# A change to a kernel

A Trainium2 kernel in raw Bass. Each change is traced through the code before it is run; then its result is given, and at the end why.

## The inputs

From the reference program:

~~~python
D_MODEL = 1024
BATCH = 1
SEQ = 128
DEPTH = 2
DEC_BATCH = 1
DEC_SEQ = 256
PAST_LEN = 128
GRID_W = 64
N_EVEN = (DEPTH + 1) // 2
N_ODD = DEPTH // 2
EPS = 1e-6
GN_EPS = 64e-5
ROPE_BASE = 10000.0
Q_BLOCK = 128
H_A = 4
DK_A = 64
DV_A = 128
ALPHA_RANK = 16
GATE_NORM = 16.0
CHUNK = 64
H_B = 8
N_B = 64
W_LORA = 64
A_LORA = 64
G_LORA = 128
H_C = 8
Q_RANK = 256
KV_RANK = 128
NOPE_C = 64
ROPE_C = 32
DV_C = 64
H_D = 4
DH_D = 64
DV_D = 128
N_EXPERTS = 16
N_GROUPS = 4
EXPERTS_PER_GROUP = N_EXPERTS // N_GROUPS
TOP_K = 2
D_FF_EXPERT = 512
MIX_WIDTH = H_A * DV_A + H_B * N_B
EVEN_SPLITS = (H_A * DK_A, H_A * DK_A, H_A * DV_A, H_A * DV_A, 2 * ALPHA_RANK,
               H_B * N_B, H_B * N_B, H_B * N_B, 2 * W_LORA, 2 * A_LORA, G_LORA)
ODD_SPLITS = (Q_RANK, KV_RANK, ROPE_C, H_D * 2 * DH_D, H_D * 2 * DH_D, H_D * DV_D)
EVEN_COLS = sum(EVEN_SPLITS)
ODD_COLS = sum(ODD_SPLITS)
kernel_name = 'hybrid_diffusion_prefix_trunk_step'
~~~

The reference program's inputs, by name, type and shape:

~~~text
x_prompt: float32 [1, 128, 1024]
x_sample: float32 [1, 256, 1024]
state_gla: float32 [1, 1, 2, 4, 64, 128]
state_rwkv: float32 [1, 1, 2, 8, 64, 64]
cache_mla_ckv: float32 [1, 1, 128, 128]
cache_mla_krope: float32 [1, 1, 128, 32]
cache_diff_k: float32 [1, 1, 4, 2, 128, 64]
cache_diff_v: float32 [1, 1, 4, 128, 128]
c: float32 [1, 1024]
c_ctx: float32 [1024]
norm_g: float32 [2, 2, 1024]
w_mod: float32 [2, 1024, 6144]
b_mod: float32 [2, 6144]
ev_w_in: float32 [1, 1024, 3488]
gla_a_up: float32 [1, 2, 16, 256]
gla_a_b: float32 [1, 2, 256]
gla_o_g: float32 [1, 128]
rw_w0: float32 [1, 2, 512]
rw_w2: float32 [1, 2, 64, 512]
rw_a0: float32 [1, 2, 512]
rw_a2: float32 [1, 2, 64, 512]
rw_g2: float32 [1, 128, 512]
rw_kk: float32 [1, 512]
rw_ka: float32 [1, 512]
rw_rk: float32 [1, 8, 64]
rw_gn_g: float32 [1, 512]
rw_gn_b: float32 [1, 512]
ev_w_out: float32 [1, 1024, 1024]
od_w_in: float32 [1, 1024, 1952]
mla_qa_g: float32 [1, 256]
mla_q_up: float32 [1, 256, 768]
mla_kva_g: float32 [1, 128]
mla_kv_up: float32 [1, 128, 1024]
mla_qn_g: float32 [1, 96]
mla_kn_g: float32 [1, 96]
diff_qn_g: float32 [1, 64]
diff_kn_g: float32 [1, 64]
diff_lam: float32 [1, 4, 64]
diff_subln_g: float32 [1, 128]
od_w_out: float32 [1, 1024, 1024]
moe_w_router: float32 [1024, 16]
moe_b_router: float32 [16]
moe_w_gate: float32 [2, 16, 1024, 512]
moe_w_up: float32 [2, 16, 1024, 512]
moe_w_down: float32 [2, 16, 512, 1024]
~~~

## The kernel

This version passes the check below. Parts that the changes do not touch are left out, as marked.

~~~python
import math
from contextlib import ExitStack
import concourse.bass as bass
from concourse import mybir
F32 = mybir.dt.float32
I32 = mybir.dt.int32
ALU = mybir.AluOpType
ACT = mybir.ActivationFunctionType
AX = mybir.AxisListType
P = 128
D = 1024
KD = D // P
# ... lines 13 to 69 left out
def bc(ap, axis, n):
    a = ap.unsqueeze(axis)
    shape = list(a.shape)
    shape[axis] = n
    return a.broadcast_to(shape)
def build(nc, io, known):
    seen = {}
    count = {"pe": 0, "act": 0, "dve": 0, "pool": 0}
    with ExitStack() as ctx:
# ... lines 79 to 87 left out
        def tick(engine, *name):
            count[engine] += 1
            if name:
                seen[name] = (engine, count[engine])
            return sem(engine), 1
        def when(*name):
            engine, value = known.get(name, ("pe", 1)) if known is not None else ("pe", 1)
            if known and name not in known:
                raise KeyError(name)
            return sem(engine), value
# ... lines 98 to 105 left out
        PB = ctx.enter_context(nc.psum_tensor("PB", [P, 8, 512], F32))
# ... lines 107 to 115 left out
        small = sb("small", 256)
# ... lines 117 to 203 left out
        vC = take(4 * 512).rearrange("p (k h n) -> p k h n", k=4, h=8)
        dqT = take(4 * NTOK).rearrange("p (h n) -> p h n", h=4)
        dkT = take(4 * 512).rearrange("p (h n) -> p h n", h=4)
        hd = take(768)
        hd2 = take(768)
        qup = u0.rearrange("p (k n) -> p k n", k=2)
        prob = take(2 * 384).rearrange("p (b n) -> p b n", b=2)
        probT = take(2 * 384).rearrange("p (b k n) -> p b k n", b=2, k=3)
        hds = [hd, prob.rearrange("p b n -> p (b n)")]
        hqs = [hd2, probT.rearrange("p b k n -> p (b k n)")]
# ... lines 214 to 219 stand in the diff
        slots_x = take(3 * CHUNK)
        xb = take(2 * D).rearrange("p (b d) -> p b d", b=2)
        xT = take(2 * KD * CAP).rearrange("p (b n) -> p b n", b=2)
        sil = take(2 * FS).rearrange("p (b n) -> p b n", b=2)
        hid = take(2 * FS).rearrange("p (b n) -> p b n", b=2)
        hidT = take(2 * KF * CAP).rearrange("p (b n) -> p b n", b=2)
        yb = take(2 * YS).rearrange("p (b d) -> p b d", b=2)
        cmoe = take(NMOE)
        route_w = take(1920)
        mask = small[:, 176:224]
# ... lines 230 to 246 left out
        for g in range(2):
            for n in range(7):
                stream += [("mix", MIX_EIN + n, ("ein", g, n))]
# ... lines 250 to 252 left out
        stream += [("mix", MIX_EOUT + n, ("outp", 0, n)) for n in range(2)]
        first, three = len(stream), EARLY_MODS + 7
        stream += [("mod", ln, ("modr", *ln)) for ln in mods_gap]
        stream += [("mix", MIX_OIN + n, ("oin", n)) for n in range(4)]
        stream += [("mod", ln, ("modr", *ln)) for ln in mods_units.values()]
        stream += [("mix", MIX_OOUT + n, ("outp", 1, n)) for n in range(2)]
# ... lines 259 to 283 left out
        per = [sum(1 for n in stream[:first] if where[n[2]] == m) for m in range(SLOTS)]
# ... lines 285 to 376 left out
        def _(pool):
# ... lines 378 to 398 left out
            def level_blocks(g, n, q, v, lvl):
# ... lines 400 to 409 left out
                if v == 1:
# ... lines 411 to 413 left out
                    nc.gpsimd.tensor_tensor(XT, bc(C("eye"), 1, 4), XT, ALU.subtract).then_inc(*tick("pool", "XT", *w, 0))
# ... lines 415 to 516 left out
        def _(pe):
            reader = [None] * 8
            def claim(b, *name):
                if reader[b] is not None:
                    pe.wait_ge(*when(*reader[b]))
                reader[b] = name
            def mm(out, lhsT, rhs, start=True, stop=True, **k):
                return nc.tensor.matmul(out, lhsT, rhs, start=start, stop=stop, **k)
            def tp(out, in_, n=P):
                return nc.tensor.transpose(out, in_, ident[0:n, 0:n])
# ... lines 527 to 529 left out
            def mod_rows(l, n, h, bank):
                w = slot[where[("modr", l, n)]]
                if h == 0:
                    chunk_landed("modr", l, n)
                    claim(bank, "mrow", l, n)
                for j in range(4):
                    ins = mm(PB[32 * j:32 * j + 32, bank, :], scTv[:, 4 * h + j, :], w[:, 4 * h + j, :], h == 0, h == 1)
                if h == 1:
                    ins.then_inc(*tick("pe", "modr", l, n))
            def mod_columns(l, n, bank, b, at=0):
                pe.wait_ge(*when("mrow", l, n))
                if at == 0:
                    claim(bank, "modT", l, n)
                reader[bank] = ("modT", l, n)
                for j in range(4):
                    ins = mm(PB[:, bank, at + 2 * j:at + 2 * j + 2], mrow[:, b, 128 * j:128 * j + 128], C("fold"))
                ins.then_inc(*tick("pe", "modp", l, n))
# ... lines 547 to 611 left out
            def scores(l, t):
                for b in range(2):
                    pe.wait_ge(*when("hT", l, 1, t, b))
                if t == order[l][0]:
                    claim(5, "scores", l)
                for k in range(KD):
                    ins = mm(PB[:, 5, 16 * t:16 * t + 16], hTv[:, k, t * P:(t + 1) * P], wrout[:, 16 * k:16 * k + 16],
                             k == 0, k == KD - 1)
                ins.then_inc(*tick("pe", "rt", l, t))
# ... lines 621 to 718 left out
            def prep(g, n, part, banks):
# ... lines 720 to 723 left out
                if part == 0:
                    pe.wait_ge(*when("loT", g, i))
                    for m, (w, bank) in enumerate(((w2, banks[0]), (a2, banks[1]))):
                        claim(bank, ("lw", "aa")[m], *u)
                        row = BIAS + 2 * m + d
                        mm(PB[:, bank, :], ident[:, row:row + 1].broadcast_to([P, P]), aup, True, False)
# ... lines 730 to 737 left out
            def turns(g, n):
# ... lines 739 to 742 left out
                for j in range(4):
                    claim(TURN[j], "TT", g, n, j)
                    for a in range(4):
                        ins = tp(PB[:, TURN[j], 128 * a:128 * a + 128], k[:, a, 128 * j:128 * j + 128])
# ... lines 747 to 780 left out
            def levels(g, n, last):
                i, d = units[g][n]
                def between(q):
                    if q == 0:
# ... lines 785 to 792 left out
                        for h in range(2):
                            mod_rows(*mods_unit[g, n], h, 2)
                    if q == 1:
                        totals(g, n)
                    if q == 2:
                        mod_columns(*mods_unit[g, n], 3, 0)
# ... lines 799 to 894 left out
            def mixed_T(name, src, t, l):
                pe.wait_ge(*when(*name))
                for b in range(2):
                    claim(6 + b, "mT", l, t, b)
                    for k in range(4):
                        ins = tp(PB[:, 6 + b, 128 * k:128 * k + 128], src(4 * b + k))
                    ins.then_inc(*tick("pe", "mixT", l, t, b))
            def router(l):
                for t in range(TILES):
                    for b in range(2):
                        claim(2 * t + b, "htok_c", l, t, b)
                        for k in range(4):
                            ins = tp(PB[:, 2 * t + b, 128 * k:128 * k + 128], hTv[:, 4 * b + k, t * P:(t + 1) * P])
# ... lines 908 to 930 left out
            def rows_T(L, i, c, b):
# ... lines 932 to 935 left out
                for k in range(KD):
                    ins = tp(PB[:, k // 4, CAP * (k % 4):CAP * (k % 4) + CAP], xb[0:CAP, b, 128 * k:128 * k + 128], CAP)
# ... lines 938 to 962 left out
            def hidden_T(L, i, c, b, cap, ahead):
                pe.wait_ge(*steps_of(L, "hid", i, c))
                pe.wait_ge(*steps_of(L, "xT_a", i, c + ahead))
                if cap == CAP:
                    for k in range(SETS):
                        tp(PB[:, 0, CAP * k:CAP * k + CAP], hid[0:CAP, b, 128 * k:128 * k + 128], CAP)
# ... lines 969 to 971 left out
                else:
                    for k in range(2):
                        ins = tp(PB[:, 0, 128 * k:128 * k + 128], hid[:, b, 128 * k:128 * k + 128])
# ... lines 975 to 988 left out
            def experts(l):
# ... lines 990 to 1028 left out
                if l == 0:
                    for m, ln in enumerate(mods_gap + [None]):
                        if ln:
                            for h in range(2):
                                mod_rows(*ln, h, 2 + m % 2)
                        if m:
                            mod_columns(*mods_gap[m - 1], 4 + (m - 1) % 2, (m - 1) % 2)
                pe.wait_ge(*when("y_all", l))
            def latents_T():
                for t in range(TILES):
                    pe.wait_ge(*when("ocn", t))
                    claim(4 + t % 2, "cqT", t)
                    for k in range(2):
                        tp(PB[:, 4 + t % 2, 128 * k:128 * k + 128], O[:, t, OCQ + 128 * k:OCQ + 128 * k + 128])
                    ins = tp(PB[:, 4 + t % 2, 256:384], O[:, t, OCKV:OCKV + 128])
# ... lines 1044 to 1046 left out
                tp(PB[:, 5, 0:128], cckv).then_inc(*tick("pe", "cT", 3))
# ... lines 1048 to 1059 left out
            def heads_T(n):
                pe.wait_ge(*when("heads", n))
                for b in range(2):
                    claim(4 + b, "headsT", n, b)
                    for h in range(4):
                        ins = tp(PB[0:96, 4 + b, 128 * h:128 * h + 128],
                                 hds[n % 2][:, 96 * (4 * b + h):96 * (4 * b + h) + 96])
                    ins.then_inc(*tick("pe", "heads_p", n, b))
            def pairs_T(out, t, src):
                b = 6 if out == "dqT" else 7
                claim(b, out, t)
                for h in range(4):
                    ins = tp(PB[:, b, 128 * h:128 * h + 128], src(h))
                ins.then_inc(*tick("pe", out + "_p", t))
            def odd_mixed_T(t):
                mixed_T(("omix1", t), lambda k: mix[t % 2][:, 128 * k:128 * k + 128], t, 1)
            def attend():
                units = [(t, m) for t in range(TILES) for m in range(16)]
                def operands(u):
                    t, m = units[u]
                    ks = [0] if t == 0 else [1, 2, 3]
                    if m < 8:
                        q, kk = hTv[0:96, m, t * P:(t + 1) * P], kT[0:96, m, 128 * ks[0]:128 * ks[0] + 128 * len(ks)]
                        vs = [vC[:, k, m, :] for k in ks]
                    else:
                        h, r = (m - 8) // 2, 64 * (m % 2)
                        q = dqT[r:r + 64, h, t * P:(t + 1) * P]
                        kk = dkT[r:r + 64, h, 128 * ks[0]:128 * ks[0] + 128 * len(ks)]
                        vt = [O[:, 0, OVD:ODD], cdv.rearrange("p h n -> p (h n)"), O[:, 1, OVD:ODD], O[:, 2, OVD:ODD]]
                        vs = [vt[k][:, 128 * h:128 * h + 128] for k in ks]
                    return q, kk, vs, len(ks)
                def scores(u):
                    q, kk, vs, n = operands(u)
                    claim(SCORES[u % 4], "prob", u)
                    mm(PB[:, SCORES[u % 4], 0:128 * n], q, kk).then_inc(*tick("pe", "sc", u))
                def turn(u):
                    n = operands(u)[3]
                    pe.wait_ge(*when("prob", u))
                    claim(2 + u % 2, "probT", u)
                    for k in range(n):
                        ins = tp(PB[:, 2 + u % 2, 128 * k:128 * k + 128], prob[:, u % 2, 128 * k:128 * k + 128])
                    ins.then_inc(*tick("pe", "pT", u))
                def values(u):
                    vs = operands(u)[2]
                    pe.wait_ge(*when("probT", u))
                    claim(4 + u % 2, "ov", u)
                    w = 64 if units[u][1] < 8 else 128
                    for k, v in enumerate(vs):
                        ins = mm(PB[:, 4 + u % 2, 0:w], probT[:, u % 2, k, :], v, k == 0, k == len(vs) - 1)
# ... lines 1109 to 1122 stand in the diff
                            mod_rows(*mods_units[u], h, 5)
                    if u - 2 in mods_units:
                        mod_columns(*mods_units[u - 2], 5, 0)
                    if u in (19, 35):
                        odd_mixed_T(u // 16 - 1)
                values(47)
            pe.wait_ge(*when("scT"))
            for n in range(EARLY_MODS):
                for h in range(2):
                    mod_rows(0, n, h, n % 2)
                if n == 1:
                    pe.wait_ge(sem("ld_const"), 16)
                if n:
                    mod_columns(0, n - 1, 2 + (n - 1) % 2, (n - 1) % 2)
                if n == 1:
                    norm(0, 0, (0,))
            mod_columns(0, EARLY_MODS - 1, 2 + (EARLY_MODS - 1) % 2, (EARLY_MODS - 1) % 2)
            for g, tiles in enumerate(((0,), (1, 2))):
# ... lines 1141 to 1163 left out
                def mods_beside(n):
                    columns = {1: 4, 2: 4, 3: 7}
                    if n in columns:
                        for ln in mods_chunk[n - 1]:
                            mod_columns(*ln, columns[n], mods_ein.index(ln) % 2)
                    for ln in mods_chunk.get(n, ()):
                        for h in range(2):
                            mod_rows(*ln, h, 5)
# ... lines 1172 to 1200 left out
            for l in range(2):
# ... lines 1202 to 1209 left out
                scores(l, order[l][2])
# ... lines 1211 to 1214 left out
        def _(act):
            def step(ins, *name):
                ins.then_inc(*tick("act", *name))
                act.wait_ge(sem("act"), count["act"])
            def fn(out, in_, f, *name, **k):
                step(nc.scalar.activation(out, in_, f, **k), *name)
# ... lines 1221 to 1224 left out
            def copies(name, tiles, chunks, width, dst, after=None):
                bank = 0
                for n in range(chunks):
                    ncol = min(512, width - 512 * n)
                    for i in range(len(tiles)):
                        if bank % 2 == 0:
                            act.wait_ge(*when(*name, "p", n, i))
                            fn(dst[:, i, 512 * n:512 * n + ncol], PB[:, bank % 4, 0:ncol], ACT.Copy, *name, "evac", n, i)
# ... lines 1233 to 1240 left out
            def gate_rows(l, s):
                if l == 0 and s == 0:
                    act.wait_ge(sem("xd_zero"), 32)
                for n in range(4):
                    act.wait_ge(*when("spread", l, s, n))
                    fn(gatev[:, n // 2, s, 512 * (n % 2):512 * (n % 2) + 512], PB[:, 4 + 2 * s + n % 2, :], ACT.Copy, "gate", l, s, n)
            def squares(l, s):
                act.wait_ge(*when("norm_in", l, s))
                for t in range(TILES):
                    fn(xn[:, 0, :], xv[:, t, :], ACT.Square, "sq", l, s, t, accum_out=small[:, t:t + 1])
                root("norm", l, s)
            def modulated(l, s, tiles=range(TILES)):
                for t in tiles:
                    act.wait_ge(*when("xnT", l, s, t, 1))
                    cond = 0 if t == 0 else 1
                    for k in range(4, 8):
# ... lines 1257 to 1266 stand in the diff
                kind, j = head_items[n]
                act.wait_ge(*when("up", n))
                if n > 1:
                    act.wait_ge(*when("heads_p", n - 2, 1))
                buf = hds[n % 2]
                if kind == "q":
                    for b in range(2):
                        fn(buf[:, 384 * b:384 * b + 384], PB[:, 6 + b, 0:384], ACT.Copy, *(("raw", n) if b else ()))
                else:
                    v = buf.rearrange("p (h n) -> p h n", h=8)
                    for b in range(2):
                        src = PB[:, 6 + b, :].rearrange("p (h n) -> p h n", h=4)
                        fn(v[:, 4 * b:4 * b + 4, 0:64], src[:, :, 0:64], ACT.Copy)
                        fn(vC[:, j, 4 * b:4 * b + 4, :], src[:, :, 64:128], ACT.Copy, *(("raw", n) if b else ()))
                    kr = ckr if j == 1 else O[:, [0, None, 1, 2][j], OKR:OKR + 32]
                    fn(v[:, :, 64:96], bc(kr, 1, 8), ACT.Copy)
                fn(hqs[n % 2], buf, ACT.Square, "hsq", n)
            def oin_copy(p):
# ... lines 1285 to 1287 left out
                fn(O[:, t, 512 * n:512 * n + ncol], PB[:, p % 4, 0:ncol], ACT.Copy, "oin", "evac", n, t)
# ... lines 1289 to 1292 left out
            def heads_out(n):
                kind, j = head_items[n]
                dst = hTv if kind == "q" else kT
                for b in range(2):
                    act.wait_ge(*when("heads_p", n, b))
                    fn(dst[0:96, 4 * b:4 * b + 4, 128 * j:128 * j + 128],
                       PB[0:96, 4 + b, :].rearrange("p (k n) -> p k n", k=4), ACT.Copy, "headsT", n, b)
            def pair_out(out, t):
                act.wait_ge(*when(out + "_p", t))
                dst, b = (dqT, 6) if out == "dqT" else (dkT, 7)
                fn(dst[:, :, 128 * t:128 * t + 128], PB[:, b, :].rearrange("p (k n) -> p k n", k=4), ACT.Copy, out, t)
            def odd_prepare():
# ... lines 1305 to 1330 left out
                fn(small[:, 60:62], small[:, 60:62], ACT.Exp, "lamexp")
# ... lines 1332 to 1336 left out
            def mod_row(l, n, bank, b):
                act.wait_ge(*when("modr", l, n))
                fn(mrow[:, b, :], PB[:, bank, :], ACT.Copy, "mrow", l, n)
            def gla_rates(g, i):
# ... lines 1341 to 1344 left out
                fn(zab[:, i, :], zab[:, i, :], ACT.Exp, scale=-1.0)
                fn(zab[:, i, :], zab[:, i, :], ACT.Ln, "ln", g, i, bias=1.0)
            def gla_sums(g, n):
# ... lines 1348 to 1351 left out
                fn(tg[:, 0, :], PB[:, 7, 0:256], ACT.Exp, scale=s, bias=C("bias", 7, 1))
                fn(tg[:, 1, :], PB[:, 7, 0:256], ACT.Exp, scale=-s)
                fn(tg[:, 2, :], PB[:, 7, 256:512], ACT.Exp, "g_exp", g, n, scale=s)
            def totals(g, n):
# ... lines 1356 to 1358 left out
                fn(small[:, 16:24], PB[:, 6, 0:8], ACT.Exp, "g_dec", g, n, scale=1.0 / 16)
                if n:
                    act.wait_ge(*when("S", g, n - 1, 1))
                fn(small[:, 32:40], PB[:, 6, 16:24], ACT.Exp, "e_wc", g, n, scale=-RW / 2, bias=C("bias", 6, 1))
            def gla_turn(g, n):
# ... lines 1364 to 1366 left out
                fn(GT.rearrange("p a h n -> p (a h n)"), PB[:, 7, :], ACT.Copy, "GT", g, n)
            def prep(g, n, part, banks):
                u, k, d = (g, n), tok[n % 2], units[g][n][1]
                if part == 0:
# ... lines 1371 to 1373 left out
                    fn(tmpE[0], PB[:, banks[0], :], ACT.Tanh, "lw", *u, scale=0.5)
# ... lines 1375 to 1377 left out
                    fn(tmpE[1], PB[:, banks[1], :], ACT.Tanh, "aa", *u, scale=0.5)
                elif part == 1:
# ... lines 1380 to 1382 left out
                    fn(k[:, 0, :], PB[:, banks[0], :], ACT.Exp, "e_exc", *u, scale=-RW / 2, bias=C("bias", 3 * d, 1))
                    act.wait_ge(*when("sum_inc", *u))
                    fn(k[:, 1, :], PB[:, banks[1], :], ACT.Exp, "e_inc", *u, scale=-RW / 2, bias=C("bias", 3 * d + 2, 1))
                else:
                    act.wait_ge(*when("rates", *u))
                    fn(tmpE[1], PB[:, banks[1], :], ACT.Exp, "e_dec", *u, scale=RW / 2, bias=C("bias", 3 * d + 1, 1))
            def turns(g, n):
                for j in (0, 2):
                    act.wait_ge(*when("tT", g, n, j))
                    fn(TT[:, j, :, :].rearrange("p a n -> p (a n)"), PB[:, TURN[j], :], ACT.Copy, "TT", g, n, j)
            def set_of(ap, q):
                return ap[:, 4 * q:4 * q + 4, :].rearrange("p h n -> p (h n)")
            def levels(g, n, last):
                for v in range(1, 6):
                    for q in range(2):
                        act.wait_ge(*when("t1", g, n, q, v))
                        fn(set_of(T18, q), PB[:, q, 0:256], ACT.Copy, "T1", g, n, q, v)
                    if v == 1:
                        act.wait_ge(*when("rh", g, n))
                        fn(RH.rearrange("p h n -> p (h n)"), PB[:, 6, :], ACT.Copy, "RH", g, n, scale=-1.0)
                        gla_sums(g, n)
                        mod_row(*mods_unit[g, n], 2, 0)
# ... lines 1405 to 1419 left out
            def solve(g, n):
                for q in range(2):
                    act.wait_ge(*when("ww", g, n, q))
                    fn(set_of(WW, q), PB[:, q, 0:256], ACT.Copy, "W", g, n, q, scale=-1.0)
                act.wait_ge(*when("maps", g, n))
                fn(QT.rearrange("p h n -> p (h n)"), PB[:, 0, :], ACT.Copy, "QT", g, n)
            known_n = {"norm": TILES, "kk": 8, "oy": 8, "dd": 4}
# ... lines 1427 to 1431 left out
            def rows_copy(L, i, c, b):
                act.wait_ge(*steps_of(L, "xT_p", i, c))
                act.wait_ge(*steps_of(L, "gu", i, c - L["k"]))
                nc.scalar.activation(xT[:, b, 0:4 * CAP], PB[:, 0, 0:4 * CAP], ACT.Copy).then_inc(L["S"]["xT_a"], 1)
# ... lines 1436 to 1440 left out
            def store(L, i, c, b, row, cap):
# ... lines 1442 to 1444 left out
                nc.scalar.activation(yb[:, b, 0:n], PB[:, 6, 0:n], ACT.Copy).then_inc(L["S"]["y_a"], 1)
# ... lines 1446 to 1456 left out
            def experts(l):
                L = base_loop[l]
                rows_copy(L, None, 0, 0)
                nc.scalar.activation(xT[:, 0, 4 * CAP:8 * CAP], PB[:, 1, 0:4 * CAP], ACT.Copy).then_inc(L["S"]["xT_v"], 1)
# ... lines 1461 to 1491 left out
                fn(small[:, 254:255], small[:, 75:76], ACT.Copy, "y_all", l)
                if l == 0:
                    for m, ln in enumerate(mods_gap):
                        mod_row(*ln, 2 + m % 2, m % 2)
            def chosen(l, t):
                act.wait_ge(sem(f"combined{t}"), 32 * (l + 1))
                fn(yg[:, t, :], yg[:, t, :], ACT.Copy, "chosen0", l, t, scale=gatek[:, t:t + 1])
# ... lines 1499 to 1502 left out
            for n in range(EARLY_MODS):
                mod_row(0, n, n % 2, n % 2)
            act.wait_ge(*when("mulA", 0, 0))
            modulated(0, 0, (0,))
            for g, tiles in enumerate(((0,), (1, 2))):
# ... lines 1508 to 1512 left out
                def ahead(n):
# ... lines 1514 to 1519 left out
                    if n == 0:
                        for i in range(len(tiles)):
                            act.wait_ge(*when("ein", g, "evac", 0, i))
                            fn(E[:, i, EWL:EWL + 128], E[:, i, EWL:EWL + 128], ACT.Tanh)
                            fn(E[:, i, EGL:EGL + 128], E[:, i, EGL:EGL + 128], ACT.Tanh, "lora", g, i, scale=0.5)
                    if n == 2:
                        for i in range(len(tiles)):
                            root("kk", g, i)
# ... lines 1528 to 1533 left out
                def mods_beside(n):
                    for ln in mods_chunk.get(n, ()):
                        mod_row(*ln, 5, mods_ein.index(ln) % 2)
# ... lines 1537 to 1549 left out
                        act.dma_start(Yd[XROW:ROWS, :].rearrange("(b p) d -> p b d", p=CAP), bc(zeros[0:CAP, :], 1, NX))\
                            .then_inc(sem("xd_zero"), 16)
                end("act", f"units{g}")
            act.wait_ge(*when("gm", 1, 0))
            act.wait_ge(*when("even", 1, 1))
            fn(tmpE[1], PB[:, 4, :], ACT.Copy, "gmc", 1, 0)
            gla_root(1, 0)
            root("oy", 1, 0)
            end("act", "out_g1")
            for l in range(2):
# ... lines 1560 to 1579 stand in the diff
                    weights_T(47)
                    root("dd", 2)
                    end("act", "attend")
                gate_rows(l, 0)
                end("act", f"mixer{l}")
                for t in order[l]:
                    square(l, 1, t, "x_mid", l, t)
                    modulated(l, 1, (t,))
                act.wait_ge(*when("rt", l, order[l][2]))
                fn(small[:, 128:176], PB[:, 5, 0:48], ACT.Sigmoid, "scores", l)
                for t in range(TILES):
                    for b in range(2):
                        act.wait_ge(*when("htok_p", l, t, b))
                        fn(htok[:, t, 512 * b:512 * b + 512], PB[:, 2 * t + b, :], ACT.Copy, "htok_c", l, t, b)
# ... lines 1594 to 1608 left out
        def _(dve):
            V = nc.vector
            def step(ins, *name):
                ins.then_inc(*tick("dve", *name))
                dve.wait_ge(sem("dve"), count["dve"])
            def tt(out, a, b, op, *name):
                step(V.tensor_tensor(out, a, b, op), *name)
            def ts(out, a, s1, s2, op0, op1, *name):
                step(V.tensor_scalar(out, a, s1, s2, op0, op1) if op1 is not None else
                     V.tensor_scalar(out, a, s1, None, op0), *name)
            def stt(out, a, s, b, op0, op1, *name):
                step(V.scalar_tensor_tensor(out=out, in0=a, scalar=s, in1=b, op0=op0, op1=op1), *name)
            def cp(out, a, *name):
                step(V.tensor_copy(out, a), *name)
            def red(out, a, *name, op=ALU.add):
                step(V.tensor_reduce(out, a, AX.X, op), *name)
            def rstd(n, scale, eps, *name):
                ts(small[:, 0:n], small[:, 0:n], scale, eps, ALU.mult, ALU.add, "var", *name)
                dve.wait_ge(*when("root", *name))
                step(V.reciprocal(small[:, 0:n], small[:, 0:n]))
                return small[:, 0:n]
            def mod_chunk(l, n, bank, at=0):
                dve.wait_ge(*when("modp", l, n))
                tt(modTv[:, l, 4 * n:4 * n + 4, :], PB[:, bank, at:at + 8].rearrange("p (j c) -> p j c", c=2),
                   bc(cols[:, COL_BM + 48 * l + 4 * n:COL_BM + 48 * l + 4 * n + 4], 2, 2), ALU.add, "modT", l, n)
                for s in range(2):
                    if n == 6 * s + 3:
                        ng = bc(cols[:, COL_NG + 8 * (2 * l + s):COL_NG + 8 * (2 * l + s) + 8], 2, 2)
                        stt(mulAv[:, l, s, :, :], modTv[:, l, 24 * s + 8:24 * s + 16, :], 1.0, ng, ALU.add, ALU.mult,
                            "mulA", l, s)
# ... lines 1639 to 1643 left out
            def norm_rows(l, s, t, j):
                v = small[:, t:t + 1]
                dve.wait_ge(*when("sq", l, s, t))
                ts(v, v, 1.0 / D, EPS, ALU.mult, ALU.add, "var", "norm", l, s, t)
                dve.wait_ge(*when("root", "norm", l, s, t))
                step(V.reciprocal(v, v))
# ... lines 1650 to 1653 left out
                ts(xn[:, j % 2, :], xv[:, t, :], v, None, ALU.mult, None, "xn", l, s, t)
# ... lines 1655 to 1660 left out
            def scale_rows(l, s, t):
                if t == 2:
                    dve.wait_ge(*when("xnT", l, s, 0, 1))
                ts(xn[:, t % 2, :], xv[:, t, :], small[:, t:t + 1], None, ALU.mult, None, "xn", l, s, t)
            def modulated(l, s, tiles=range(TILES)):
                for t in tiles:
                    cond = 0 if t == 0 else 1
                    dve.wait_ge(*when("xnT", l, s, t, 0))
                    for k in range(4):
                        ts(hTv[:, k, t * P:(t + 1) * P], PB[:, 6, 128 * k:128 * k + 128],
# ... lines 1671 to 1683 left out
            def h8(ap, h=8):
                return ap.rearrange("p (h n) -> p h n", h=h)
            def lora_T(g, i):
# ... lines 1687 to 1689 left out
                ts(loT[:, i, 2, :], PB[:, 6 + i, 256:384], 0.5, 0.5, ALU.mult, ALU.add, "loT", g, i)
            def keys(g, i):
                kk, tmp = kkn[:, i, :], T18.rearrange("p h n -> p (h n)")
                tt(kk, E[:, i, EKB:EKB + 512], R(rowsE, "rw_kk"), ALU.mult)
                tt(tmp, kk, kk, ALU.mult)
                red(small[:, 0:8], h8(tmp))
                r = rstd(8, 1.0, EPS, "kk", g, i)
                tt(h8(kk), h8(kk), bc(r, 2, 64), ALU.mult)
            def bonus(g, i):
# ... lines 1699 to 1701 left out
                red(bon[:, i, :], h8(tmp))
            def gla_rates(g, i):
                dve.wait_ge(*when("ln", g, i))
                stt(LA[:, i, :], PB[:, 6 + i, :], 0.0, zab[:, i, :], ALU.min, ALU.subtract, "la", g, i)
# ... lines 1706 to 1725 left out
            def prep(g, n, part):
                i, d = units[g][n]
                u, k = (g, n), tok[n % 2]
                if part == 0:
# ... lines 1730 to 1732 left out
                    stt(k[:, 2, :], tmpE[1], 1.0, kkn[:, i, :], ALU.add, ALU.mult)
                elif part == 1:
                    stt(k[:, 3, :], tmpE[1], -1.0, R(rowsE, "rw_ka"), ALU.add, ALU.mult, "rates", *u)
                elif part == 2:
                    stt(k[:, 3, :], k[:, 3, :], 2.0, E[:, i, EKB:EKB + 512], ALU.add, ALU.mult)
# ... lines 1738 to 1750 left out
            def gram(g, n):
                d = units[g][n][1]
                tri, lvl_t = (C("tri0"), C("lvl1")) if d == 0 else (C("tri1"), C("lvl0"))
                for q in range(2):
# ... lines 1755 to 1765 left out
                    tt(X, bc(C("eye"), 1, 4), X, ALU.subtract, "X", g, n, q, 0)
            def levels(g, n, last):
                for v in range(1, 6):
                    if v == 4:
                        gla_att(g, n)
                    for q in range(2):
                        m4 = slice(4 * q, 4 * q + 4)
                        if v < 5:
                            dve.wait_ge(*when("dx", g, n, q, v))
                            tt(X8[:, m4, :], X8[:, m4, :], PB[:, q, 256:512].rearrange("p (h n) -> p h n", h=4),
                               ALU.subtract, "X", g, n, q, v)
                        dve.wait_ge(*when("dxt", g, n, q, v))
                        tt(XT8[:, m4, :], XT8[:, m4, :], PB[:, 4 + q, 0:256].rearrange("p (h n) -> p h n", h=4),
                           ALU.subtract, "XT", g, n, q, v)
                    if v == 1:
                        mod_chunk(*mods_unit[g, n], 3)
# ... lines 1782 to 1815 left out
            def gla_squares(g, i, tmp):
                o, v = oG[:, i, :], small[:, 40:44]
                tt(tmp, o, o, ALU.mult)
                red(v, h8(tmp, 4))
                ts(v, v, 1.0 / 128, EPS, ALU.mult, ALU.add, "var", "og", g, i)
            def gla_gated(g, i):
                o, v = oG[:, i, :], small[:, 40:44]
                dve.wait_ge(*when("root", "og", g, i))
                step(V.reciprocal(v, v))
                tt(h8(o, 4), h8(o, 4), bc(v, 2, 128), ALU.mult)
                dve.wait_ge(sem("ld_gain"), 48)
                tt(h8(o, 4), h8(o, 4), bc(gla_gain, 1, 4), ALU.mult)
                dve.wait_ge(*when("siluG", g, i))
                tt(o, o, E[:, i, EG:EG + 512], ALU.mult)
            def rwkv_centered(g, i, tmp):
                y = yR[:, i, :]
                red(small[:, 8:16], h8(y))
                ts(small[:, 8:16], small[:, 8:16], 1.0 / 64, None, ALU.mult, None)
                tt(h8(y), h8(y), bc(small[:, 8:16], 2, 64), ALU.subtract)
                tt(tmp, y, y, ALU.mult)
                red(small[:, 0:8], h8(tmp))
                ts(small[:, 0:8], small[:, 0:8], 1.0 / 64, GN_EPS, ALU.mult, ALU.add, "var", "oy", g, i)
            def rwkv_scaled(g, i, tmp):
                y = yR[:, i, :]
                tt(h8(tmp), h8(E[:, i, EVB:EVB + 512]), bc(bon[:, i, :], 2, 64), ALU.mult)
                dve.wait_ge(*when("root", "oy", g, i))
                step(V.reciprocal(small[:, 0:8], small[:, 0:8]))
                tt(h8(y), h8(y), bc(small[:, 0:8], 2, 64), ALU.mult)
# ... lines 1844 to 1886 left out
            def route(l):
# ... lines 1888 to 1893 left out
                cum, xbk, off, ov, rec = w(16), w(16), w(16), w(16), w(4)
# ... lines 1895 to 1902 left out
                dve.wait_ge(*when("scores", l))
# ... lines 1904 to 1908 left out
                red(rank, c1.rearrange("p (g j) -> p g j", j=4))
                ts(mask, rank, 1.5, None, ALU.is_lt, None)
                tt(sel, sel, mask, ALU.mult)
                red(gsc, v4(sel))
# ... lines 1913 to 1916 left out
                red(grank[:, 0:12], c1[:, 0:48].rearrange("p (g j) -> p g j", j=4))
                ts(grank[:, 0:12], grank[:, 0:12], 0.5, None, ALU.is_lt, None)
                tt(v4(mask), v4(mask), bc(grank[:, 0:12], 2, 4), ALU.mult, "mask", l)
                tt(gw, mask, s, ALU.mult)
                red(rec[:, 0:TILES], v16(gw))
                step(V.reciprocal(rec[:, 0:TILES], rec[:, 0:TILES]))
                tt(v16(gw), v16(gw), bc(rec[:, 0:TILES], 2, 16), ALU.mult)
# ... lines 1924 to 1926 left out
                stt(picked.rearrange("p (t e) -> p t e", e=2), place[:, :, 0:2], 1.0, v16(mask)[:, :, 0:2], ALU.add, ALU.mult)
                for e in range(2):
                    for t in range(TILES):
                        ts(hot[:, e, t, :], M("slots"), picked[:, 2 * t + e:2 * t + e + 1], None, ALU.is_equal, None,
# ... lines 1931 to 1933 left out
                red(rank, big.rearrange("p (g j) -> p g j", j=16))
                ts(f0, rank, 0.5, None, ALU.is_lt, None)
                tt(f0, f0, mask, ALU.mult)
                tt(f1, mask, f0, ALU.subtract)
# ... lines 1938 to 1941 left out
                red(rk, big16)
                ts(base, rk, float(FULL), float(CAP - SMALL), ALU.min, ALU.mult)
                stt(base, rk, float(SMALL), base, ALU.mult, ALU.add)
                ts(cap, rk, FULL - 0.5, float(CAP - SMALL), ALU.is_lt, ALU.mult)
                ts(cap, cap, float(SMALL), None, ALU.add, None)
                tt(ov, cum, cap, ALU.subtract)
                ts(xbk, ov, 0.5, None, ALU.is_ge, None)
                stt(xbk, ov, CAP + 0.5, xbk, ALU.is_ge, ALU.add)
                stt(xbk, ov, 2 * CAP + 0.5, xbk, ALU.is_ge, ALU.add)
                tt(big16, bc(xbk, 1, 16), tri, ALU.mult)
                red(off, big16)
                tt(cum, off, xbk, ALU.add)
                ts(ov, off, float(CAP), float(XROW), ALU.mult, ALU.add)
                tt(ov, ov, base, ALU.subtract)
                tt(ov, ov, cap, ALU.subtract)
# ... lines 1957 to 1960 left out
                for ch, f in enumerate((f0, f1)):
                    tt(c2[:, 0:48], f, gw, ALU.mult)
                    red(gatek[:, 3 * ch:3 * ch + 3], v16(c2[:, 0:48]))
                    tt(f, f, row, ALU.mult)
                    red(rec[:, 0:3], v16(f))
                    cp(rows_i[:, 3 * ch:3 * ch + 3], rec[:, 0:3], *(("dst", l) if ch else ()))
                tt(big[:, 0:16 * NX].rearrange("p (b e) -> p b e", e=16), bc(cum, 1, NX),
                   M("extra").rearrange("p (b e) -> p b e", e=16), ALU.is_le)
                red(off[:, 0:NX], big[:, 0:16 * NX].rearrange("p (b e) -> p b e", e=16))
                ts(off[:, 0:NX], off[:, 0:NX], float(NE - 1), None, ALU.min, None)
# ... lines 1971 to 1974 left out
                red(off, big16)
                cp(xtab[:, 0:NE], off, "rows", l)
            def rows_copy(L, i, c, b):
                dve.wait_ge(*steps_of(L, "xT_p", i, c))
                dve.wait_ge(*steps_of(L, "gu", i, c - L["k"]))
                V.tensor_copy(xT[:, b, 4 * CAP:8 * CAP], PB[:, 1, 0:4 * CAP]).then_inc(L["S"]["xT_v"], 1)
            def hidden(L, i, c, b, cap):
# ... lines 1982 to 1984 left out
                V.tensor_tensor(hid[:, b, 0:n], sil[:, b, 0:n], PB[:, 4 + b, 0:n], ALU.mult).then_inc(L["S"]["hid"], 1)
            def hidden_copy(L, i, c, b, cap):
                dve.wait_ge(*steps_of(L, "hT_p", i, c))
                dve.wait_ge(*steps_of(L, "dn", i, c - L["k"]))
                V.tensor_copy(hidT[:, b, 0:KF * cap], PB[:, 0, 0:KF * cap]).then_inc(L["S"]["hT_v"], 1)
            def out_copy(L, i, c, b, cap):
# ... lines 1991 to 1993 left out
                V.tensor_copy(yb[:, b, n:2 * n], PB[:, 7, 0:n]).then_inc(L["S"]["y_v"], 1)
            def experts(l):
# ... lines 1996 to 2030 left out
                if l == 0:
                    for m, ln in enumerate(mods_gap):
                        mod_chunk(*ln, 4 + m % 2)
            def combine(l, t):
# ... lines 2035 to 2038 left out
                stt(y0, y1, gatek[:, 3 + t:4 + t], y0, ALU.mult, ALU.add)
# ... lines 2040 to 2051 left out
            def head_norm(v, tmp, nh, width, gain, *name):
                tt(tmp, v, v, ALU.mult)
                red(small[:, 0:nh], tmp)
# ... lines 2055 to 2057 left out
            def heads_sum(n):
                v = small[:, 16 + 8 * (n % 2):24 + 8 * (n % 2)]
                dve.wait_ge(*when("hsq", n))
                red(v, h8(hqs[n % 2]))
                ts(v, v, 1.0 / 96, EPS, ALU.mult, ALU.add, "var", "h", n)
            def heads_norm(n):
                kind, j = head_items[n]
                t = j if kind == "q" else [0, 0, 1, 2][j]
                hv, r = h8(hds[n % 2]), small[:, 16 + 8 * (n % 2):24 + 8 * (n % 2)]
                dve.wait_ge(*when("root", "h", n))
                step(V.reciprocal(r, r))
                tt(hv, hv, bc(r, 2, 96), ALU.mult)
                tt(hv, hv, bc(R(rowsO, "mla_qn_g" if kind == "q" else "mla_kn_g"), 1, 8), ALU.mult)
                if t:
                    rope(hv[:, :, 64:96], t, "c", 8, h8(hqs[n % 2])[:, :, 0:32])
                seen[("heads", n)] = ("dve", count["dve"])
            def pair_norm(t):
                v = h8(O[:, t, OQD:OVD], 16)
# ... lines 2076 to 2078 left out
                if t:
                    rope(v, t, "d", 16, h8(sq2[:, t % 2, :], 16))
# ... lines 2081 to 2088 left out
            def odd_prepare():
# ... lines 2090 to 2092 left out
                ts(small[:, 0:3], small[:, 0:3], 1.0 / 256, EPS, ALU.mult, ALU.add)
                ts(small[:, 3:6], small[:, 3:6], 1.0 / 128, EPS, ALU.mult, ALU.add, "var", "c")
                oin_copy(3)
                dve.wait_ge(*when("root", "c"))
                step(V.reciprocal(small[:, 0:6], small[:, 0:6]))
                for t in range(TILES):
                    for c0, w, gn, a in ((OCQ, 256, "mla_qa_g", 0), (OCKV, 128, "mla_kva_g", 3)):
                        v = O[:, t, c0:c0 + w]
                        stt(v, v, small[:, a + t:a + t + 1], R(rowsO, gn), ALU.mult, ALU.mult, *(("ocn", t) if a else ()))
# ... lines 2102 to 2111 left out
                red(small[:, 60:62], lt_, "lamsum")
                for n in range(len(head_items)):
# ... lines 2114 to 2117 left out
                    if n == 4:
                        oin_copy(9)
                        for t in range(TILES):
                            dve.wait_ge(*when("dsq", t))
                            red(small[:, 80 + 16 * t:96 + 16 * t], h8(sq2[:, t % 2, :], 16), "dsum", t)
                        ts(small[:, 80:128], small[:, 80:128], 1.0 / 64, EPS, ALU.mult, ALU.add, "var", "d")
                    if n == 5:
                        dve.wait_ge(*when("root", "d"))
                        step(V.reciprocal(small[:, 80:128], small[:, 80:128]))
                        pair_norm(0)
                        oin_copy(11)
                for t in (1, 2):
                    pair_norm(t)
                dve.wait_ge(*when("lamexp"))
                tt(small[:, 62:63], small[:, 61:62], small[:, 60:61], ALU.subtract)
                ts(small[:, 62:63], small[:, 62:63], -LAM_INIT, None, ALU.add, None)
# ... lines 2134 to 2142 stand in the diff
                    ts(m, m, -((96 if u % 16 < 8 else 64) ** -0.5), None, ALU.mult, None, "nmax", u)
                def out(u):
                    t, m = u // 16, u % 16
                    dve.wait_ge(*when("pv", u))
                    rec = small[:, 68:69]
                    step(V.reciprocal(rec, small[:, 240 + u % 4:241 + u % 4]))
                    if m < 8:
                        ts(mix[t % 2][:, 64 * m:64 * m + 64], PB[:, 4 + u % 2, 0:64], rec, None, ALU.mult, None, "ov", u)
                        return
                    o = mix[t % 2][:, 512 + 128 * ((m - 8) // 2):640 + 128 * ((m - 8) // 2)]
                    if m % 2 == 0:
                        ts(o, PB[:, 4 + u % 2, 0:128], rec, None, ALU.mult, None, "ov", u)
                    else:
                        tt(rec, rec, small[:, 62:63], ALU.mult)
                        stt(o, PB[:, 4 + u % 2, 0:128], rec, o, ALU.mult, ALU.add, "ov", u)
                def squares(t):
                    od, tmp = h8(mix[t % 2][:, 512:1024], 4), h8(hd[:, 0:512], 4)
                    tt(tmp, od, od, ALU.mult)
                    red(small[:, 0:4], tmp)
                    ts(small[:, 0:4], small[:, 0:4], 1.0 / 128, EPS, ALU.mult, ALU.add, "var", "dd", t)
                def subnorm(t):
                    od, r = h8(mix[t % 2][:, 512:1024], 4), small[:, 0:4]
                    dve.wait_ge(*when("root", "dd", t))
                    step(V.reciprocal(r, r))
# ... lines 2167 to 2180 stand in the diff
                    if u in (17, 33):
                        subnorm(u // 16 - 1)
                    if u in (19, 35):
                        mixed(1, u // 16 - 1)
                out(47)
                squares(2)
                subnorm(2)
            step(V.memset(scT[:, :], 0.0), "scT0")
            step(V.memset(zeros, 0.0), "zeros")
            step(V.memset(small[:, 70:80], 0.0))
# ... lines 2191 to 2194 left out
            for n in range(EARLY_MODS):
                mod_chunk(0, n, 2 + n % 2)
# ... lines 2197 to 2200 left out
            for n, (which, value) in enumerate(ahead):
                V.memset(small[:, 80 + n:81 + n], 0.0).then_inc(which, value)
            for g, tiles in enumerate(((0,), (1, 2))):
                if g == 0:
                    step(V.memset(loT[32:64, :, 3, :], 1.0))
                def ahead(n):
# ... lines 2207 to 2209 left out
                    if g and n in (1, 2, 3):
                        for ln in mods_chunk[n - 1]:
                            mod_chunk(*ln, {1: 4, 2: 4, 3: 7}[n])
# ... lines 2213 to 2293 left out
    same = (a // CH) == (b // CH)
# ... lines 2295 to 2304 left out
    row, col = np.arange(P)[:, None] % CH, np.arange(CH)[None, :]
# ... lines 2306 to 2401 left out
~~~

## The check

Each version is built for the chip and then run in the instruction-level simulator with its race detector on. The run must end, and the outputs must be finite and agree with the reference within bounds. A version can fail by a data race, a semaphore race, a deadlock, NaN or inf, wrong values, a read of memory that it has not written, or a refusal by the build. The simulator fills memory that was never written with NaN and refuses most reads of bytes that still belong to an earlier tile.

## Change 1, to the kernel above

~~~diff
--- before.py
+++ after.py
@@ -214,6 +214,8 @@
         sq2 = take(2 * D).rearrange("p (b n) -> p b n", b=2)
         mix = [sq2[:, 0, :], sq2[:, 1, :]]
         SCORES = (0, 1, 6, 7)
+        prob4 = [a[:, 0:512].rearrange("p (h n) -> p h n", h=4) for a in (hd, prob.rearrange("p b n -> p (b n)"))]
+        probT4 = [a[:, 0:512].rearrange("p (h n) -> p h n", h=4) for a in (hd2, probT.rearrange("p b k n -> p (b k n)"))]
         head_items = [("k", kt) for kt in range(4)] + [("q", t) for t in range(TILES)]
         mods_units = {16 * t + m: (1, 4 + 3 * t + k) for t in range(TILES) for k, m in enumerate((1, 5, 9)) if 3 * t + k < 8}
         take = carve(0)
@@ -1109,14 +1111,48 @@
                     ins.then_inc(*tick("pe", "pv", u))
                 for s in ("act", "dve"):
                     pe.wait_ge(*when("end", s, "odd_prep"))
-                for u in (0, 1):
-                    scores(u)
-                for u in range(48):
+                def scores4(b):
+                    claim(b % 2, "below", b)
+                    for j in range(4):
+                        q, kk, vs, n = operands(4 * b + j)
+                        ins = mm(PB[:, b % 2, 128 * j:128 * j + 128], q, kk)
+                    ins.then_inc(*tick("pe", "sc4", b))
+                def turn4(b):
+                    pe.wait_ge(*when("prob4", b))
+                    claim(2 + b % 2, "probT4", b)
+                    for j in range(4):
+                        ins = tp(PB[:, 2 + b % 2, 128 * j:128 * j + 128], prob4[b % 2][:, j, :])
+                    ins.then_inc(*tick("pe", "pT4", b))
+                def values4(b):
+                    pe.wait_ge(*when("probT4", b))
+                    claim(6 + b % 2, "ov4", b)
+                    w = 64 if b < 2 else 128
+                    for j in range(4):
+                        ins = mm(PB[:, 6 + b % 2, w * j:w * j + w], probT4[b % 2][:, j, :], operands(4 * b + j)[2][0])
+                    ins.then_inc(*tick("pe", "pv4", b))
+                def mod4(b):
+                    for h in range(2):
+                        mod_rows(*mods_units[4 * b + 1], h, 5)
+                scores4(0)
+                scores4(1)
+                mod4(0)
+                for b in range(4):
+                    turn4(b)
+                    if b < 2:
+                        scores4(b + 2)
+                    else:
+                        scores(14 + b)
+                    values4(b)
+                    if b < 3:
+                        mod_columns(*mods_units[4 * b + 1], 4, 0)
+                    if b < 2:
+                        mod4(b + 1)
+                for u in range(16, 48):
                     if u % 2 == 0 and u + 2 < 48:
                         scores(u + 2)
                         scores(u + 3)
                     turn(u)
-                    if u:
+                    if u > 16:
                         values(u - 1)
                     if u in mods_units:
                         for h in range(2):
@@ -1257,10 +1293,18 @@
                         fn(hTv[:, k, t * P:(t + 1) * P], PB[:, 7, 128 * (k - 4):128 * (k - 4) + 128], ACT.Identity,
                            *(("hT", l, s, t, 1) if k == 7 else ()), scale=mulAv[:, l, s, k, cond:cond + 1],
                            bias=modTv[:, l, 24 * s + k, cond:cond + 1])
+            def exp4(b):
+                act.wait_ge(*when("below", b))
+                fn(prob4[b % 2], prob4[b % 2], ACT.Exp, "prob4", b, scale=(96 if b < 2 else 64) ** -0.5)
+            def turned4(b):
+                act.wait_ge(*when("pT4", b))
+                if b > 1:
+                    act.wait_ge(*when("pv4", b - 2))
+                fn(probT4[b % 2].rearrange("p h n -> p (h n)"), PB[:, 2 + b % 2, :], ACT.Copy, "probT4", b)
             def weights_T(u):
-                n = 128 if u < 16 else 384
+                n = 384
                 act.wait_ge(*when("pT", u))
-                if u > 1:
+                if u > 17:
                     act.wait_ge(*when("pv", u - 2))
                 fn(probT[:, u % 2, :, :].rearrange("p k n -> p (k n)")[:, 0:n], PB[:, 2 + u % 2, 0:n], ACT.Copy, "probT", u)
             def heads_raw(n):
@@ -1560,20 +1604,30 @@
                 if l == 1:
                     odd_prepare()
                     end("act", "odd_prep")
-                    for u in range(48):
+                    exp4(0)
+                    exp4(1)
+                    for b in range(4):
+                        if b < 3:
+                            mod_row(*mods_units[4 * b + 1], 5, 0)
+                        turned4(b)
+                        if b < 2:
+                            exp4(b + 2)
+                    act.wait_ge(*when("sum4", 3))
+                    act.wait_ge(*when("pv4", 3))
+                    for u in range(16, 48):
                         m = u % 16
-                        n = 128 if u < 16 else 384
-                        if u - 1 in mods_units:
+                        n = 384
+                        if u - 1 in mods_units and u > 16:
                             mod_row(*mods_units[u - 1], 5, 0)
                         act.wait_ge(*when("nmax", u))
-                        if u >= 2:
+                        if u >= 18:
                             act.wait_ge(*when("pT", u - 2))
-                        if u >= 4:
+                        if u >= 20:
                             act.wait_ge(*when("ov", u - 4))
                         scale = (96 if m < 8 else 64) ** -0.5
                         fn(prob[:, u % 2, 0:n], PB[:, SCORES[u % 4], 0:n], ACT.Exp, "prob", u,
                            bias=small[:, 64 + u % 4:65 + u % 4], scale=scale, accum_out=small[:, 240 + u % 4:241 + u % 4])
-                        if u:
+                        if u > 16:
                             weights_T(u - 1)
                         if u in (17, 33):
                             root("dd", u // 16 - 1)
@@ -2134,9 +2188,9 @@
                 end("dve", "odd_prep")
             def attend():
                 def top(u):
-                    n = 128 if u < 16 else 384
+                    n = 384
                     dve.wait_ge(*when("sc", u))
-                    if u >= 4:
+                    if u >= 20:
                         dve.wait_ge(*when("prob", u - 4))
                     m = small[:, 64 + u % 4:65 + u % 4]
                     red(m, PB[:, SCORES[u % 4], 0:n], op=ALU.max)
@@ -2167,14 +2221,45 @@
                     ts(r, r, 1.0 - LAM_INIT, None, ALU.mult, None)
                     tt(od, od, bc(r, 2, 128), ALU.mult)
                     tt(od, od, bc(R(rowsO, "diff_subln_g"), 1, 4), ALU.mult, "omix1", t)
-                top(0)
-                top(1)
-                for u in range(48):
-                    if u - 3 in mods_units:
+                def below(b):
+                    m, p4 = small[:, 244:248], PB[:, b % 2, :].rearrange("p (h n) -> p h n", h=4)
+                    dve.wait_ge(*when("sc4", b))
+                    red(m, p4, op=ALU.max)
+                    if b > 1:
+                        dve.wait_ge(*when("pT4", b - 2))
+                    tt(prob4[b % 2], p4, bc(m, 2, 128), ALU.subtract, "below", b)
+                def sums4(b):
+                    dve.wait_ge(*when("prob4", b))
+                    red(small[:, 248:252], prob4[b % 2], "sum4", b)
+                    step(V.reciprocal(small[:, 248:252], small[:, 248:252]))
+                def out4(b):
+                    rec, p = small[:, 248:252], PB[:, 6 + b % 2, :]
+                    dve.wait_ge(*when("pv4", b))
+                    if b < 2:
+                        tt(h8(mix[0][:, 256 * b:256 * b + 256], 4), h8(p[:, 0:256], 4), bc(rec, 2, 64), ALU.mult, "ov4", b)
+                        return
+                    for a in range(2):
+                        o, r = mix[0][:, 256 * b + 128 * a:256 * b + 128 * a + 128], rec[:, 2 * a + 1:2 * a + 2]
+                        ts(o, p[:, 256 * a:256 * a + 128], rec[:, 2 * a:2 * a + 1], None, ALU.mult, None)
+                        tt(r, r, small[:, 62:63], ALU.mult)
+                        stt(o, p[:, 256 * a + 128:256 * a + 256], r, o, ALU.mult, ALU.add, *(("ov4", b) if a else ()))
+                below(0)
+                below(1)
+                for b in range(4):
+                    sums4(b)
+                    if b < 2:
+                        below(b + 2)
+                    else:
+                        top(14 + b)
+                    out4(b)
+                    if b < 3:
+                        mod_chunk(*mods_units[4 * b + 1], 4)
+                for u in range(16, 48):
+                    if u - 3 in mods_units and u > 18:
                         mod_chunk(*mods_units[u - 3], 5)
                     if u + 2 < 48:
                         top(u + 2)
-                    if u:
+                    if u > 16:
                         out(u - 1)
                     if u in (16, 32):
                         squares(u // 16 - 1)
~~~

### Trace

1. The hunks, in order.
- H1: new views `prob4` = first 512 floats of `hd` and `prob`; `probT4` = first 512 of `hd2` and `probT`, each [128,4,128].
- H2 (PE): units 0..15 become batches b=0..3: `scores4` banks 0/1, `turn4` banks 2/3, `values4` banks 6/7, `mod4` bank 5, `mod_columns` bank 4; the loop starts at 16.
- H3 (ACT): `exp4`, `turned4`; `weights_T` waits on `pv` only for u>17.
- H4 (ACT): batch loop, waits on `sum4 3` and `pv4 3`, thresholds raised.
- H5 (DVE): `top` waits on `prob u-4` only for u>=20.
- H6 (DVE): `below`, `sums4`, `out4`, `small[244:252]`, `mod_chunk` from bank 4.

2. Names. `mods_units` has keys 1,5,9,17,21,25,33,37, so `4*b+1` for b=0..2 gives 1,5,9. PE's `u-2 in mods_units` first hits at u=19, ACT's `u-1` at 18, DVE's `u-3` at 20; each mod is handled once per engine. `pT 16` serves ACT u=18, `ov 16` serves u=20, `pv 16` serves `weights_T(18)`. Every name waited on is ticked.

3. Shapes and operands. For t=0, `ks=[0]`, so `kk` is 128 wide. Four single matmuls with start and stop fill 512 columns of a bank; the Trainium skill, page "PSUM — Partial Sum Buffer", states the first-matmul flag clears bits, not data, so earlier blocks survive. Each new DVE instruction has one PSUM input. Operands on partitions 64..127 (odd m) alternate row tiles inside `scores4(2)` and `scores4(3)`: j=0 rows 0..63, j=1 rows 64..127, all four into one bank.

4. Do those matmuls collide? b=2 gives m=8..11, `r = 64 * (m % 2)` = 0,64,0,64. The outputs `PB[:, b % 2, 128*j:128*j+128]` all cover 128 partitions of bank 0. The same PSUM page states that different row tiles may not write one bank at once, that software must synchronise them, and that two such writes of one tiling mode into one bank and quadrant raise a collision. `scores4` puts no wait between j and j+1. The Trainium skill, page "TensorE: Matmul & The Clock Gate", states that matmuls in distinct row groups run concurrently, starting a few ns apart. The old `scores(u)` sent neighbours to different banks through `SCORES[u % 4]`; that separation is removed. Units 8 and 9 write bank 0 from row tiles 0 and 64 with nothing ordering them: a PSUM bank conflict, on every schedule. For b=0,1 all operands start at row 0, so only b=2,3 are affected.

5. Deadlock before that point? PE: scores4(0), scores4(1), mod4(0), turn4(0) needs `prob4 0`, which needs `below 0`, which needs `sc4 0`. `scores4(2)` claims bank 0 on `below 0`. `values4(0)` needs `probT4 0`: ACT runs exp4(0), exp4(1), mod_row (needs `modr`, issued), turned4(0). `mod_columns` needs `mrow`. `mod4(1)` claims bank 5 on the previous `mrow`. `mod_columns(5)` claims bank 4 on `modT` of unit 1, which DVE gives after `out4(0)`, needing `pv4 0`. `values4(2)` needs `ov4 0`. At b=2 `scores(16)` claims bank 0 on `below 2`, which needs `sc4 2` and `pT4 0`. At u=16, `scores(18)`, `scores(19)` claim banks 6, 7 on `ov4 2`, `ov4 3`; `out4(3)` follows `top(17)` and needs `pv4 3`. No cycle forms.

6. `prob4` reuse. `below(2)` writes `hd`, read by `exp4(0)`, `sums4(0)` and `turn4(0)`: `sums4(0)` precedes on DVE with `step`, and `pT4 0` is waited. `below(3)` likewise after `sums4(1)` and `pT4 1`. First writes: `below(0)` waits `sc4 0`, issued after both `odd_prep` ends and after `heads_T` in PE order, whose completion the in-order matmul tick covers.

7. `probT4` reuse. `turned4(2)` overwrites `hd2` after `pv4 0`; `turned4(3)` overwrites `probT` after `pv4 1`. `weights_T(16)`, `weights_T(17)` write `probT` after ACT's wait on `pv4 3`. `prob 16` writes `prob[0:384]` and `prob 17` writes 384..768, overlapping `prob4[1]` 0..512: readers are `sums4(3)`, covered by `sum4 3`, and `turn4(3)`, covered by `pv4 3`. `squares(0)` writes `hd` after `out4(3)`, which follows `turn4(2)`.

8. `small`. Columns 244..247 and 248..251 are DVE only and step-ordered; 240..243 are the accumulators, 254 is `y_all`, `mask` ends at 223. `top(16)`, `top(17)` write 64, 65 with no earlier reader in this phase; `top(18)`, `top(19)` write 66, 67. The accumulators 240..243 are first written by units 16..19 and read after `pv`. Lines 230 to 246 are left out, so other aliases there cannot be traced.

9. `mrow[:, 0]` and banks 4, 5. ACT's second `mod_row` waits `modr` of unit 5, issued after `mod_columns(1)` on PE, so the read of `mrow` is finished. `values(16)` claims bank 4 on `modT` of unit 9; `values(17)` claims bank 5 on `mrow` of unit 9. At u=17 `mod_rows` then claims bank 5 on `ov 17`; DVE gives `out(17)` at u=18 after `top(20)`, and `scores(20)` is issued at PE u=18. The printed order has at PE u=17: turn(17), values(16), mod_rows; so the claim there is still on `mrow 9`, and values(17) at u=18 claims on the new `mrow`. This corrects the line above, and no cycle arises.

10. Values. `exp(scale*(s-max))` equals the old form. For b=2, `o` starts at 512+128a, heads 0 and 1; b=3 gives 768+128a, heads 2 and 3. Blocks j=2a and 2a+1 lie at 256a and 256a+128, with the odd one scaled by `small[62:63]`. For b<2 the columns are 256b+64j = 64m. `rec` is rewritten by `sums4(b+1)` only after `out4(b)`.

11. Weighing. Semaphores, buffer reuse and arithmetic all close on printed lines. The remaining fault is step 4: consecutive matmuls in `scores4(2)` from row tiles 0 and 64 write bank 0 without a wait, certain on every schedule. Whether the builder refuses this first is not shown, and the Trainium skill does not say. The forecast is a PSUM bank conflict reported as a data race.

Verdict before the run: it fails with a data race (chance of passing: 35 in 100).

### Result

The version failed with a data race.

~~~text
PsumBankConflict: PSUM bank conflict (core 0): PE WRITE(PB) and the earlier PE WRITE(PB) both use PSUM bank 0, partitions 0-31, and nothing orders them: the earlier instruction is PE instruction #6301 and engine PE is only synchronized with PE instructions through #6284. PSUM collision: two Tensor Engine matmuls from different row tiles (stationary operands at SBUF partitions 0 and 64, tiling mode 64x128) write the same PSUM bank quadrant (partitions 0-127 and 0-127) without ordering. The PE array runs different row tiles of one tiling mode concurrently; on trn2 this is NRT error 1004 (PSUM_COLLISION) at 4 or more fp32 columns per matmul and silently wrong sums at 1-2 columns.
Prior Instruction I-7831 :  PE Matmult wait:S[dve]>=669 out=[dt.float32@PB_set:[[4096, 128], [1, 128]]] in=[dt.float32@arena_set+19648:[[27272, 64], [1, 128]], dt.float32@arena_set+18112:[[27272, 64], [1, 128]]] start_tensor_calc=True stop_tensor_calc=True tile_size=(64, 128) tile_position=(0, 0) 
Current Instruction I-7832 :  PE Matmult out=[dt.float32@PB_set+128:[[4096, 128], [1, 128]]] in=[dt.float32@arena_set+1765056:[[27272, 64], [1, 128]], dt.float32@arena_set+1763520:[[27272, 64], [1, 128]]] start_tensor_calc=True stop_tensor_calc=True tile_size=(64, 128) tile_position=(64, 0) 
~~~

## Trying a fix

Step 4 found this fault. I-7831 and I-7832 are units 8 and 9 of `scores4(2)`, at row tiles 0 and 64, both in bank 0 of `PB`. `scores4(3)` repeats it in bank 1. A repair must order each neighbouring pair by completion; a counted wait keeps the batches.

~~~diff
--- before.py
+++ after.py
@@ -1117,4 +1117,7 @@
                         q, kk, vs, n = operands(4 * b + j)
                         ins = mm(PB[:, b % 2, 128 * j:128 * j + 128], q, kk)
+                        if b > 1 and j < 3:
+                            ins.then_inc(*tick("pe"))
+                            pe.wait_ge(sem("pe"), count["pe"])
                     ins.then_inc(*tick("pe", "sc4", b))
                 def turn4(b):
~~~

Each of the first three matmuls in `scores4(2)` and `scores4(3)` now signals its completion, and PE waits for it before the next row tile writes the bank. The wait depends only on earlier PE work, so it closes no cycle; the six added ticks shift later counts consistently through `tick`. The remaining risk is a fault hidden until now, above all another use of `small[:, 244:252]` in left-out lines. Buffer reuse and arithmetic otherwise close. Chance of passing: 84 in 100.

The patched version passed the check.

The pass confirms that the waits remove the conflict on banks 0 and 1 and that no other fault the check can see was hidden; the patched version was not run on a chip. The patch cures the fault. It gives up the overlap of neighbouring matmuls in `scores4(2)` and `scores4(3)`. The sentence "A repair must order each neighbouring pair by completion" is too strict: the output bank in `scores4` is another place to mend, with a bank of its own for each row tile.

## Why change 1 failed

The rule is in the message and in the Trainium skill, page "PSUM — Partial Sum Buffer": different row tiles of one tiling mode must not write one bank and quadrant unordered. Before the change, `SCORES[u % 4]` sent neighbouring units to different banks, and `claim` ordered each reuse. By that page the failing version would raise error 1004 on a chip: its 128 columns per matmul are above the 4 from which that error was measured (not run).

The trace in hindsight. Step 4 decided it, with the right pair, bank and rule. The result settles step 11's doubt: the build accepted the kernel and the simulator reported the conflict.

Step 3, "Each new DVE instruction has one PSUM input", is false: the reduce and reciprocal in `sums4` and `tt(r, r, small[:, 62:63], ...)` have none; the true bound is at most one. Step 9, "`mod_rows` then claims bank 5 on `ov 17`", is false: the claim is on `mrow` of unit 9, as the step itself corrected. Its earlier "`values(17)` claims bank 5 on `mrow` of unit 9" is false too: that claim comes after the `mod_rows` at u=17 and waits on the `mrow` of unit 17, which the step also corrected.

Step 6 (the place of the `heads_T` calls) and step 8 ("DVE only") rest on left-out lines, so step 11, "Semaphores, buffer reuse and arithmetic all close on printed lines", is false. The trace named no second fault, and the patched version showed none.

To carry over. When a change packs several matmuls into column blocks of one PSUM bank, list the start partition of each one's operands. If they put the matmuls in different row tiles of one tiling mode, as 0 and 64 do here, and the outputs share a quadrant of the bank, the matmuls need separate banks, or a wait for the earlier one's completion or an explicit drain.
